# A change to a kernel

A Trainium2 kernel in raw Bass. Each change is traced through the code before it is run; then its result is given, and at the end why.

## The inputs

From the reference program:

~~~python
D_MODEL = 1024
BATCH = 1
SEQ = 256
DEPTH = 1
N_BRANCH = 4
BRANCH_WIDTH = 512
RWKV_HEADS = 8
RWKV_HEAD_DIM = BRANCH_WIDTH // RWKV_HEADS
RWKV_DECAY_RANK = 64
RWKV_ICL_RANK = 64
RWKV_VALUE_RANK = 32
RWKV_GATE_RANK = 128
RWKV_LNX_EPS = 64e-5
HGRN_HEADS = 4
HGRN_HEAD_DIM = BRANCH_WIDTH // HGRN_HEADS
MLSTM_HEADS = 4
MLSTM_HEAD_DIM = BRANCH_WIDTH // MLSTM_HEADS
CHUNK = 64
LRU_BLOCKS = 8
LRU_BLOCK_DIM = BRANCH_WIDTH // LRU_BLOCKS
LRU_C = 8.0
CONV_WIDTH = 4
N_EXPERTS = 32
TOP_K = 4
D_EXPERT = 1024
SWIGLU_LIMIT = 7.0
SWIGLU_ALPHA = 1.702
EXPERT_BLOCK = 128
D_PLE = 256
LN_EPS = 1e-5
NORM_EPS = 1e-6
DEEPNORM_ALPHA = (2 * DEPTH) ** 0.25
DEEPNORM_BETA = (8 * DEPTH) ** -0.25
RWKV_SPLITS = (BRANCH_WIDTH, BRANCH_WIDTH, BRANCH_WIDTH, RWKV_DECAY_RANK, RWKV_ICL_RANK, RWKV_GATE_RANK)
RWKV_COLS = 3 * BRANCH_WIDTH + RWKV_DECAY_RANK + RWKV_ICL_RANK + RWKV_GATE_RANK
HGRN_COLS = 4 * BRANCH_WIDTH
MLSTM_COLS = 4 * BRANCH_WIDTH + 2 * MLSTM_HEADS
def setup_inputs(seed=0):
    out = dict(first_inputs(seed))
    for name, value in second_inputs(seed + 1).items():
        if name != "x":
            out[name + "_2"] = value
    return out
def setup_inputs(seed=0):
    import zlib
    import numpy as np
    out = dict(_drawn_inputs(seed))
    spreads = {}
    factors = {'rwkv_w2': 2.7,
     'rwkv_lnx_b': 3.67,
     'mlstm_conv_b': 3.399,
     'mlstm_i_bias': 200.0,
     'lru_bx': 7.214,
     'lru_ba': 8.0,
     'expert_b_gu': 4.614,
     'expert_b_down': 3.439,
     'ev_a_q_norm_2': 8.0,
     'ev_a_k_norm_2': 8.0,
     'od_c_q_norm_2': 8.0,
     'od_c_k_norm_2': 8.0,
     'od_c_sinks_2': 8.0,
     'od_d_scale_2': 3.005}
    for name, (base, spread) in spreads.items():
        noise = np.random.default_rng([zlib.crc32(name.encode()), seed]).standard_normal(out[name].shape)
        drawn = base * np.exp(spread * noise) if base else spread * noise
        out[name] = jnp.asarray(drawn.astype(out[name].dtype))
    for name, factor in factors.items():
        out[name] = (out[name] * factor).astype(out[name].dtype)
    return out
~~~

## The kernel

This version passes the check below. Parts that the changes do not touch are left out, as marked.

~~~python
from contextlib import ExitStack
import numpy as np
import concourse.bass as bass
from concourse import mybir
F32 = mybir.dt.float32
ALU = mybir.AluOpType
ACT = mybir.ActivationFunctionType
AX = mybir.AxisListType
P = 128
T1 = 256
META = 16
T2 = T1 + META
D = 1024
DT = D // P
# ... lines 15 to 55 left out
    pairs = [(n, d) for n in range(4) for d in range(DT)]
# ... lines 57 to 171 left out
    def __init__(self, sem, count=0):
        self.sem, self.posts, self.takes, self.turn, self.turn_post = sem, count, count, None, None
# ... lines 174 to 176 left out
    def post(self):
        self.posts += 1
        return self.sem, 1
    def take(self, n=1):
        self.takes += n
        return self.sem, self._value(self.takes, self.turn)
    def posted(self):
        return self.sem, self._value(self.posts, self.turn_post)
# ... lines 185 to 210 left out
    def take(self, pe, n=1):
        chunk, place = divmod(self.at, CHUNK_TILES)
        slot = chunk % self.slots
        assert place + n <= CHUNK_TILES
        if place == 0:
            uses = chunk // self.slots + 1
            if self.turn is not None:
                uses = self.turn[0] * self.turn[1] + uses
            pe.wait_ge(self.loaded[slot], uses * 16)
            assert self.pending is None
            if chunk or self.turn is not None:
                self.pending = (chunk - 1) % self.slots
        self.at += n
        return self.ring[:, self.places[slot], place * P:(place + n) * P]
# ... lines 225 to 227 left out
    sem, count = K.spare.pop() if K.spare else (K.new_semaphore(name), 0)
# ... lines 229 to 232 left out
    K.counts = []
def matmul(K, out, lhsT, rhs, start, stop, signal=None):
    ins = K.nc.tensor.matmul(out, lhsT, rhs, start=start, stop=stop)
    if signal is not None:
        ins.then_inc(*signal.post())
    elif K.weights.pending is not None:
        ins.then_inc(K.weights.used[K.weights.pending], 1)
        K.weights.pending = None
    return ins
def stream_linear(K, pe, n_out, x, k_tiles, tokens, ready, free, banks=(0, 1, 2, 3), side=None, x_ready=None,
                  last_ready=None):
# ... lines 244 to 265 left out
        self.K, self.n, self.write, self.begun, self.written = K, n, write, 0, 0
        self.ready, self.free = Signal(K.new_semaphore(name + "_ready")), Signal(K.new_semaphore(name + "_free"))
    def tensor(self, pe, n=1):
        K = self.K
        for j in range(self.begun, self.begun + n):
            if j >= 2:
                pe.wait_ge(*self.free.take())
            for k in range(DT):
                matmul(K, K.bank[6 + j % 2][:, 0:T1], K.weights.take(pe), K.x[:, k, 0:T1], k == 0, k == DT - 1,
                       self.ready if k == DT - 1 else None)
        self.begun += n
        assert self.begun <= self.n
    def scalar(self, act, n=1):
        for j in range(self.written, self.written + n):
            act.wait_ge(*self.ready.take())
            self.write(act, j, self.K.bank[6 + j % 2][:, 0:T1]).then_inc(*self.free.post())
        self.written += n
# ... lines 283 to 287 left out
        self.K, self.out, self.begun = K, out, 0
        self.ready, self.free = Signal(K.new_semaphore(name + "_ready")), Signal(K.new_semaphore(name + "_free"))
    def tensor(self, pe, n=1):
        K = self.K
        for k in range(self.begun, self.begun + n):
            w = K.weights.take(pe, 4)
            for b in range(2):
                matmul(K, K.bank[6 + b][:, :], K.x[:, k, b * P:(b + 1) * P], w, k == 0, k == DT - 1, self.ready if k == DT - 1 else None)
        self.begun += n
        assert self.begun <= DT
    def scalar(self, act):
        for b in range(2):
            act.wait_ge(*self.ready.take())
            act.activation(self.out[:, b, :], self.K.bank[6 + b][:, :], ACT.Copy).then_inc(*self.free.post())
# ... lines 302 to 306 left out
        self.K = K
# ... lines 308 to 312 left out
        self.begun = self.gated = self.added = self.paused = 0
# ... lines 314 to 317 left out
    def tensor(self, pe, n=1):
        K = self.K
        for i in range(self.begun, self.begun + n):
            if i > self.paused:
                pe.wait_ge(*self.g_free.take())
            for k in range(DT):
                matmul(K, K.bank[6][:, 0:T1], K.weights.take(pe), K.x[:, k, 0:T1], k == 0, k == DT - 1, self.g_ready if k == DT - 1 else None)
            if i > self.paused:
                pe.wait_ge(*self.b_free.take())
            for k in range(WT):
                matmul(K, K.bank[7][:, 0:T1], K.weights.take(pe), K.y_branch[:, i // DT, k, :], k == 0, k == WT - 1,
                       self.b_ready if k == WT - 1 else None)
        self.begun += n
    def scalar(self, act, n=1):
        for i in range(self.gated, self.gated + n):
            act.wait_ge(*self.g_ready.take())
            if i >= 2:
                act.wait_ge(*self.p_free.take())
            act.activation(self.gate[:, i % 2, :], self.K.bank[6][:, 0:T1], ACT.Sigmoid).then_inc(*self.g_sb.post())
        self.gated += n
    def vector(self, dve, n=1):
        for i in range(self.added, self.added + n):
            branch, d = divmod(i, DT)
            dve.wait_ge(*self.g_sb.take())
            dve.wait_ge(*self.b_ready.take())
            dst = self.prod[:, i % 2, :] if branch else self.merged[:, d, :]
            dve.tensor_tensor(out=dst, in0=self.K.bank[7][:, 0:T1], in1=self.gate[:, i % 2, :], op=ALU.mult).then_inc(*self.b_free.post())
            dve.wait_ge(*self.b_free.posted())
            if branch:
                ins = dve.tensor_tensor(out=self.merged[:, d, :], in0=self.merged[:, d, :], in1=self.prod[:, i % 2, :], op=ALU.add)
            else:
                ins = dve.engine_nop()
            ins.then_inc(*self.p_free.post())
            dve.wait_ge(*self.p_free.posted())
        self.added += n
# ... lines 353 to 359 left out
    K.hgrn_q, K.hgrn_f, K.hgrn_v = sb("hgrn_q", [P, 4, T1]), sb("hgrn_f", [P, 4, T1]), sb("hgrn_v", [P, 2, W])
    K.hgrn_g = K.y_branch[:, 1]
    K.mlstm_z, K.mlstm_v = sb("mlstm_z", [P, 8, T1 + 3]), sb("mlstm_v", [P, 2, W])
    K.mlstm_o = K.y_branch[:, 2]
    K.lru_z, K.lru_gelu = sb("lru_z", [P, 4, T1 + 3]), K.y_branch[:, 3]
# ... lines 365 to 370 left out
    K.hgrn_in, K.hgrn_rows = Beside(K, "hg_z", 12, hgrn_write), RowsBeside(K, "hg_v", K.hgrn_v)
    K.mlstm_in, K.mlstm_rows = Beside(K, "ml_z", 12, mlstm_write), RowsBeside(K, "ml_v", K.mlstm_v)
    K.lru_in = Beside(K, "lr_z", 8, lru_write)
    K.gated = GatedBeside(K, st)
# ... lines 375 to 377 left out
    def then(ins):
        ins.then_inc(*chain.post())
        eng.wait_ge(*chain.posted())
    return then
class Norm:
    def __init__(self, K, st, name, x, out, lhsT, count, eps, mean=True, whole=False, banks=(4, 5)):
        self.K, self.x, self.out, self.lhsT, self.count, self.eps, self.mean, self.whole = \
# ... lines 385 to 390 left out
        self.rstd = st.enter_context(K.nc.sbuf_tensor(name + "_rstd", [P, cols], F32))
        self.given = new_signal(K, name + "_norm_given")
        self.summed = new_signal(K, name + "_norm_summed")
        self.var = new_signal(K, name + "_norm_var")
        self.root = new_signal(K, name + "_norm_root")
# ... lines 396 to 421 left out
    def dve(self, dve, chain, last, between=None):
        K, c = self.K, 1.0 / self.count
# ... lines 424 to 459 left out
    def __init__(self, K, st, name, x, mean_by, gather_by, spread_by, count, eps, banks=(4, 5)):
        self.K, self.x, self.mean_by, self.gather_by, self.spread_by, self.count, self.eps, self.banks = \
# ... lines 462 to 464 left out
        self.given, self.summed, self.squared, self.gathered, self.var, self.root, self.inverse, self.ready, self.chain = \
# ... lines 466 to 479 left out
    def spread(self, pe):
        pe.wait_ge(*self.inverse.take())
        for j in range(4):
            ins = self.K.nc.tensor.matmul(self.K.bank[self.banks[j // 2]][:, j % 2 * T1:j % 2 * T1 + T1], self.spread_by[0:HEAD_ROWS, j * P:(j + 1) * P],
                                          self.rows[:, :], start=True, stop=True)
        ins.then_inc(*self.ready.post())
    def scalar(self, act):
        act.wait_ge(*self.var.take())
        act.activation(self.rows[:, :], self.rows[:, :], ACT.Sqrt).then_inc(*self.root.post())
# ... lines 489 to 511 left out
        self.K, self.x, self.eps = K, x, eps
        self.mean_at, self.square_at = K.bank[mean_bank][:, 0:T1], K.bank[square_bank][:, 0:T1]
        self.sq = st.enter_context(K.nc.sbuf_tensor(name + "_squares", [P, DT, T1], F32, side="right"))
        self.rstd = st.enter_context(K.nc.sbuf_tensor(name + "_rstd", [P, T1], F32, side="right"))
        self.meaned, self.centred, self.squared, self.summed, self.var, self.root, self.inverse, self.scaled, self.ready = \
# ... lines 517 to 556 left out
        self.K, self.n, self.squares, self.gather_by, self.spread_by, self.count, self.sum_bank, self.banks = \
            K, n, squares, gather, spread, count, sum_bank, banks
        self.rows = st.enter_context(K.nc.sbuf_tensor(name + "_head_rms", [HEAD_ROWS, T2], F32))
        self.squared, self.gathered, self.var, self.root, self.inverse, self.ready, self.free, self.chain = \
# ... lines 561 to 567 left out
    def spread(self, pe, j):
        if j == 0:
            pe.wait_ge(*self.inverse.take())
        if j >= len(self.banks):
            pe.wait_ge(*self.free.take())
        self.K.nc.tensor.matmul(self.K.bank[self.banks[j % len(self.banks)]][:, 0:T2], self.spread_by[0:HEAD_ROWS, j * P:(j + 1) * P],
                                self.rows[:, :], start=True, stop=True).then_inc(*self.ready.post())
        if j == self.n - 1:
            pe.wait_ge(*self.free.take(len(self.banks)))
    def scalar(self, act):
        act.wait_ge(*self.var.take())
        act.activation(self.rows[:, :], self.rows[:, :], ACT.Sqrt).then_inc(*self.root.post())
    def vector(self, dve):
        self.variance(dve)
        self.invert(dve)
# ... lines 583 to 645 left out
    nc, block, bank, col = K.nc, K.block, K.bank, K.col
    T = T1
# ... lines 648 to 652 left out
        con = load_constants(K, st, "rwkv")
        gather, spread = sb("pair_gather", [P, 4 * HEAD_ROWS]), sb("pair_spread", [HEAD_ROWS, 4 * P])
# ... lines 655 to 661 left out
        beside, beside_rows = K.hgrn_in, K.hgrn_rows
        ops = sb("chunk_inputs", [P, 4, 4, T])
        at, rt, bt, kt = (ops[:, n, :, :] for n in range(4))
# ... lines 665 to 846 left out
    nc, block, bank = K.nc, K.block, K.bank
# ... lines 848 to 859 left out
    made, kept, turned, turned_sb, p0_ready, p0_sb, joined, joined_sb = (
        new_signal(K, "rwc_" + n) for n in ("products", "products_kept", "rows", "rows_sb", "p0", "p0_sb", "level", "level_sb"))
    w_ready, w_sb, u_ready, u_sb, s_ready, s_sb, y_ready, y_sb, chain = (
        new_signal(K, "rwc_" + n) for n in ("w", "w_sb", "u", "u_sb", "state", "state_sb", "y", "y_sb", "chain"))
    at, rt, bt, kt = (ops[:, n, :, :] for n in range(4))
# ... lines 865 to 1002 left out
        then = linker(dve, chain)
# ... lines 1004 to 1006 left out
        before, upto = con["rwkv_before"][:, 0:R], con["rwkv_before"][:, R:2 * R]
# ... lines 1008 to 1016 left out
        then(dve.tensor_tensor(out=xi[:, :, :], in0=m[:, :, :], in1=every(joins(len(RW_BLOCKS)), UNITS), op=ALU.mult))
# ... lines 1018 to 1052 left out
    nc, block, bank, col = K.nc, K.block, K.bank, K.col
    T = T1
# ... lines 1055 to 1058 left out
        con = load_constants(K, st, "hgrn")
        gather, spread = sb("head_gather", [P, 4 * HEAD_ROWS]), sb("head_spread", [HEAD_ROWS, 4 * P])
# ... lines 1061 to 1065 left out
        beside, beside_rows, gated = K.mlstm_in, K.mlstm_rows, K.gated
# ... lines 1067 to 1077 left out
        rms = RowsNorm(K, st, "hg", o[:, :, :], None, gather, spread, P, 1e-6)
# ... lines 1079 to 1205 left out
    nc, block, bank, col = K.nc, K.block, K.bank, K.col
    T = T1
# ... lines 1208 to 1211 left out
        con = load_constants(K, st, "mlstm")
        gather, spread = sb("head_gather", [P, 4 * HEAD_ROWS]), sb("head_spread", [HEAD_ROWS, 4 * P])
# ... lines 1214 to 1219 left out
        beside, gated = K.lru_in, K.gated
# ... lines 1221 to 1368 left out
def lru_branch(K):
    nc, block, bank, col = K.nc, K.block, K.bank, K.col
    T = T1
    y = K.y_branch[:, 3]
    with ExitStack() as st:
        def sb(name, shape):
            return st.enter_context(nc.sbuf_tensor("lru_" + name, shape, F32))
# ... lines 1376 to 1384 left out
        la, exps, var, root = (new_signal(K, "lr_" + n) for n in ("log_a", "exps", "one_minus", "root"))
# ... lines 1386 to 1446 left out
def merge_and_router(K):
    nc, block, bank, col = K.nc, K.block, K.bank, K.col
    T = T1
    with ExitStack() as st:
        def sb(name, shape):
            return st.enter_context(nc.sbuf_tensor("router_" + name, shape, F32, side="right"))
# ... lines 1453 to 1459 left out
        p_in, bd, before = sb("p", [P, 2, T]), sb("b_down", [NE, D]), sb("before", [P, P])
# ... lines 1461 to 1465 left out
        top, first, total = sb("top", [P, 2, 8]), sb("neg_first", [P, 2]), sb("total", [P, 2])
        sig, mixed = sb("ple_gate", [P, 2, T]), sb("ple", [P, 2, T])
        lg_ready, shifted, exps, gates_rows, turned, gates_ready = \
# ... lines 1469 to 1471 left out
        g_ready, g_free, p_ready, p_used, summed, b_ready, link = \
# ... lines 1473 to 1661 left out
def experts(K):
    nc, block, bank = K.nc, K.block, K.bank
    T, S, HW = T1, SLOTS_SMALL, D // 2
    with ExitStack() as st:
        def sb(name, shape):
            return st.enter_context(nc.sbuf_tensor("expert_" + name, shape, F32))
        bgu, slots_row, sel, pick, xs, xt = K.b_gu, K.slots, K.sel, K.pick, K.xs, K.xt
        sel_ready, pick_ready, gathered, xs_sb, xt_ready, xt_sb = K.sel_ready, K.pick_ready, K.gathered, K.xs_sb, K.xt_ready, K.xt_sb
        spread, spread_t = sb("spread_rows", [P, 2, 2, S]), sb("spread", [P, T])
# ... lines 1671 to 1714 left out
        def _(pe):
# ... lines 1716 to 1771 left out
            posted = [gathered, xt_ready, gate_ready, up_ready, ht_ready, y_ready, out_ready]
# ... lines 1773 to 1888 left out
def second_norm(K):
    nc, block, bank, col = K.nc, K.block, K.bank, K.col
    with ExitStack() as st:
# ... lines 1892 to 1895 left out
        turned, added = new_signal(K, "l2_turned"), new_signal(K, "l2_added")
# ... lines 1897 to 1934 left out
class RmsOfX:
    def __init__(self, K, ctx):
        self.K = K
        self.sq, self.rstd = (ctx.enter_context(K.nc.sbuf_tensor(n, s, F32)) for n, s in (("x_squares", [P, 2, T2]), ("x_rms", [P, T2])))
        self.squared, self.summed, self.var, self.root, self.inverse, self.hn_ready = \
# ... lines 1940 to 1955 left out
    def scalar(self, act):
        act.wait_ge(*self.var.take())
        act.activation(self.rstd[:, :], self.rstd[:, :], ACT.Sqrt).then_inc(*self.root.post())
    def gained(self, dve, gain, layer, xg, t0=0):
        for j in range(DT):
            dve.tensor_scalar(xg[:, j, :], self.K.x[:, j, t0:T2], self.K.col(gain, layer * DT + j), None, ALU.mult).then_inc(*self.hn_ready.post())
    def inverse_root(self, dve):
        dve.wait_ge(*self.summed.take(DT))
        dve.tensor_scalar(self.rstd[:, :], self.K.bank[6][:, 0:T2], 1.0 / D, 1e-6, ALU.mult, ALU.add).then_inc(*self.var.post())
        dve.wait_ge(*self.root.take())
        dve.reciprocal(self.rstd[:, :], self.rstd[:, :]).then_inc(*self.inverse.post())
        dve.wait_ge(*self.inverse.posted())
    def vector(self, dve, gain, layer, hn, t0=0):
        dve.wait_ge(*self.summed.take(DT))
        dve.tensor_scalar(self.rstd[:, :], self.K.bank[6][:, 0:T2], 1.0 / D, 1e-6, ALU.mult, ALU.add).then_inc(*self.var.post())
        dve.wait_ge(*self.root.take())
        dve.reciprocal(self.rstd[:, :], self.rstd[:, :]).then_inc(*self.inverse.post())
        dve.wait_ge(*self.inverse.posted())
# ... lines 1974 to 1979 stand in the diff
    T = T2 - t0
    name = f"{gain[:4]}_{layer}"
    with ExitStack() as st:
        def sb(n, shape):
            return st.enter_context(nc.sbuf_tensor(name + n, shape, F32))
        xg, h = sb("_x_gained", [P, DT, T]), sb("_h", [P, FFT, T])
        s, up = sb("_silu", [P, 2, T]), sb("_up", [P, 2, T])
        rms = K.rms
# ... lines 1988 to 2039 left out
class Attention:
# ... lines 2041 to 2051 left out
    def pairs(self):
# ... lines 2053 to 2056 left out
    def tensor(self, pe):
        K, nc, bank = self.K, self.K.nc, self.K.bank
        pairs = self.pairs()
        def scores(m):
            heads, qt = pairs[m]
            to = self.extent(qt)
            if m:
                pe.wait_ge(*self.s_read.take())
            for j, h in enumerate(heads):
                if h is None:
                    for t in range(4):
                        ins = nc.tensor.matmul(bank[0][:, 0:to], self.joint[0](t), self.joint[1](t), start=t == 0, stop=t == 3)
                else:
                    q0 = self.queries[qt][0]
                    ins = nc.tensor.matmul(bank[j][:, 0:to], self.q(h)[:, q0:q0 + P], self.k(h)[:, 0:to], start=True, stop=True)
            ins.then_inc(*self.s_ready.post())
# ... lines 2073 to 2082 left out
        def values(m):
# ... lines 2084 to 2089 left out
            if heads[0] is None:
                for t in range(4):
                    c = slice(32 * t, 32 * t + 32)
                    for kt, (k0, kn) in enumerate(KEYS[qt]):
                        right = self.pt[:, kt, c] if kt < full else self.pt_rest[0:kn, 0, c]
                        ins = nc.tensor.matmul(out[:, c], self.joint[2](t, kt)[0:kn, :], right, start=kt == 0, stop=kt == full)
            else:
                for kt, (k0, kn) in enumerate(KEYS[qt]):
                    for j, h in enumerate(heads):
                        right = self.pt[:, j * full + kt, :] if kt < full else self.pt_rest[0:kn, j, :]
# ... lines 2100 to 2114 stand in the diff
        pairs = self.pairs()
        def exponentials(m):
            heads, qt = pairs[m]
            b, to = m % 2, self.extent(qt)
            act.wait_ge(*self.max_ready.take())
            for j, h in enumerate(heads):
                last = j == len(heads) - 1 and self.sink is None
                act.activation(self.p[:, b, j, 0:to], self.s[:, j, 0:to], ACT.Exp, bias=self.mx[:, b, j:j + 1],
                               accum_out=self.total[:, b, j:j + 1]).then_inc(*(self.e_ready if last else self.exps).post())
            if self.sink is not None:
                act.activation(self.extra[:, b, :], self.extra[:, b, :], ACT.Exp).then_inc(*self.e_ready.post())
        def turned(m):
            heads, qt = pairs[m]
            full, rest, n = len(KEYS[qt]) - 1, KEYS[qt][-1][1], len(heads)
            act.wait_ge(*self.t_ready.take())
# ... lines 2130 to 2143 stand in the diff
        pairs = self.pairs()
        def masked(m):
            heads, qt = pairs[m]
# ... lines 2147 to 2169 left out
        def read_out(m):
            heads, qt = pairs[m]
            dve.wait_ge(*self.o_ready.take())
            if heads[0] is None:
                src = bank[4 + m % 2][:, 0:P].rearrange("p (t c) -> p t c", c=32)
                for r, c in ((0, 0), (64, 16)):
                    ins = dve.tensor_copy(self.out[r:r + 64, 0:4, 2 * P:T2], src[r:r + 64, :, c:c + 16])
            else:
                q0 = self.queries[qt][0]
# ... lines 2179 to 2214 stand in the diff
class Turned:
    def __init__(self, K, name, columns, tmp):
        self.K, self.columns, self.tmp, self.begun, self.written = K, columns, tmp, 0, 0
        self.ready, self.free = new_signal(K, name + "_turned"), new_signal(K, name + "_turned_sb")
        self.in_sb = columns.free.reader()
    def skip(self, n):
        self.in_sb.take(n)
    def tensor(self, pe, bank, wait):
        K = self.K
        pe.wait_ge(*self.in_sb.take())
        if wait:
            pe.wait_ge(*self.free.take())
        for t, (t0, tn) in enumerate(Q3):
            ins = K.nc.tensor.transpose(K.bank[bank][0:tn, t * P:(t + 1) * P], self.tmp[:, self.begun % 2, t0:t0 + tn], K.con["eye"][:, :])
        ins.then_inc(*self.ready.post())
        self.begun += 1
    def scalar(self, act, bank, out):
        act.wait_ge(*self.ready.take())
        act.activation(out[:, 0:2, :], self.K.bank[bank][:, 0:2 * P].rearrange("p (a f) -> p a f", a=2), ACT.Copy)
# ... lines 2234 to 2240 stand in the diff
        if n < 8:
            self.columns.tensor(pe, 6)
            self.rotation.tensor(pe, n)
        elif n < 16:
            if n == 9:
                pe.wait_ge(*self.rotation.read.take())
                self.turned.skip(16)
# ... lines 2248 to 2254 stand in the diff
            self.columns.scalar(act, 6)
        elif n < 16:
            if n > 8:
# ... lines 2258 to 2264 stand in the diff
            self.rotation.vector(dve, n)
class Rotation:
    def __init__(self, K, st, con, bqk, kept):
        self.K, self.con, self.bqk, self.kept = K, con, bqk, kept
        self.t1, self.t2 = (st.enter_context(K.nc.sbuf_tensor("ret_" + n, [P, T2], F32)) for n in ("cos_part", "sin_part"))
        self.ready, self.read, self.chain = (new_signal(K, "re_" + n) for n in ("turned", "turned_read", "rotated"))
    def tensor(self, pe, j):
        K = self.K
        if j == 0:
            pe.wait_ge(*self.kept)
        else:
            pe.wait_ge(*self.read.take())
        K.nc.tensor.matmul(K.bank[7][:, 0:T2], self.con["rot"][:, :], self.bqk[:, j, :], start=True, stop=True).then_inc(*self.ready.post())
    def vector(self, dve, j):
        con, q = self.con, self.bqk[:, j, :]
        then = linker(dve, self.chain)
        then(dve.tensor_tensor(out=self.t1[:, :], in0=q, in1=con["cos"][:, :], op=ALU.mult))
        dve.wait_ge(*self.ready.take())
        dve.tensor_tensor(out=self.t2[:, :], in0=self.K.bank[7][:, 0:T2], in1=con["sin"][:, :], op=ALU.mult).then_inc(*self.read.post())
        dve.wait_ge(*self.read.posted())
        then(dve.tensor_tensor(out=self.t1[:, :], in0=self.t1[:, :], in1=self.t2[:, :], op=ALU.add))
        scale = con["ret_q" if j < 4 else "ret_k"][:, (j % 4) * T2:(j % 4 + 1) * T2]
        then(dve.tensor_tensor(out=q, in0=self.t1[:, :], in1=scale, op=ALU.mult))
def even_mixer(K):
    nc, block, bank, col = K.nc, K.block, K.bank, K.col
    T = T2
    with ExitStack() as outer:
        def sb(st, name, shape):
            return st.enter_context(nc.sbuf_tensor("even_" + name, shape, F32))
# ... lines 2294 to 2298 left out
        with ExitStack() as st:
            con = load_constants(K, st, "even")
            score, gains = sb(st, "score", [P, 3, T]), sb(st, "gains", [P, 2])
# ... lines 2302 to 2306 left out
            aqk, av = sb(st, "aq_ak", [P, 8, T]), sb(st, "av", [P, 3, W])
            heads = HeadNorm(K, st, "ev", 8, y[:, 4:12], con["pair_gather"], con["pair_spread"], 64, 4, (5, 4))
            hn, tmp = sb(st, "hn", [P, DT, T]), sb(st, "turn", [P, 2, T])
            iw = sb(st, "iw", [P, 3, 8])
            last = sb(st, "last_queries", [P, 4, P])
            few_masked, few_spread = new_signal(K, "ev_last_mask"), new_signal(K, "ev_last_mask_spread")
            with ExitStack() as early:
                iq = sb(early, "iq_ik", [P, 5, T])
# ... lines 2315 to 2317 left out
            def write(act, j, src):
                if 5 <= j < 13:
                    act.activation(y[:, 4 + j - 5, :], src, ACT.Square).then_inc(*heads.squared.post())
                dst = iq[:, j, :] if j < 5 else aqk[:, j - 5, :] if j < 13 else tmp[:, (j - 13) % 2, :] if j < 17 else \
                    bqk[:, j - 17, :] if j < 25 else bg[:, j - 25, :] if j < 33 else tmp[:, (j - 33) % 2, :]
                return act.activation(dst, src, ACT.Copy)
            columns = Columns(K, "ev_z", hn, write)
# ... lines 2325 to 2334 stand in the diff
                def index_scores(n):
                    qt, h = divmod(n, 8)
                    if n >= 3:
                        pe.wait_ge(*ix_free.take())
                    rr = slice(64 * (h % 2), 64 * (h % 2) + 64)
                    q0, qn = Q3[qt]
                    to = attn.extent(qt)
# ... lines 2342 to 2380 stand in the diff
                pe.wait_ge(*turned.free.take())
# ... lines 2382 to 2401 stand in the diff
                    then(dve.tensor_scalar(iw[0:qn, qt, :], bank[5][0:qn, 8 * qt:8 * qt + 8], 8 ** -0.5 * 64 ** -0.5, None, ALU.mult))
                then(dve.memset(last[:, :, :], 0.0))
                n = 0
                for qt, (q0, qn) in enumerate(Q3):
                    to = attn.extent(qt)
                    s = score[0:qn, qt, 0:to]
                    for h in range(8):
# ... lines 2409 to 2411 left out
                        dve.wait_ge(*ix_free.posted())
# ... lines 2413 to 2415 left out
                for qt in (2, 0, 1):
# ... lines 2417 to 2427 left out
                    done = few_masked if qt == 2 else link
                    ins.then_inc(*done.post())
                    dve.wait_ge(*done.posted())
                heads.vector(dve)
# ... lines 2432 to 2443 stand in the diff
        retention(K, ret_mask, bqk, bg, bv, y)
def retention(K, con, bqk, bg, bv, y):
    nc, block, bank = K.nc, K.block, K.bank
    T = T2
    with ExitStack() as st:
        def sb(name, shape):
            return st.enter_context(nc.sbuf_tensor("ret_" + name, shape, F32))
# ... lines 2451 to 2460 left out
        def _(pe):
            def scores(h, jts):
                rr = slice(64 * (h % 2), 64 * (h % 2) + 64)
                for jt in jts:
                    j0, jn = Q3[jt]
                    ins = nc.tensor.matmul(bank[2 if jt == 2 else jt + 3 * (h % 2)][0:jn, j0:T], bqk[rr, 4 + h // 2, j0:j0 + jn], bqk[rr, h // 2, j0:T],
                                           start=True, stop=True)
                if 2 in jts:
                    ins.then_inc(*s_ready.post())
# ... lines 2470 to 2538 left out
def out_projection(K, name, y, n_in, t0=0, x_ready=None):
    block, bank = K.block, K.bank
    ready, free = new_signal(K, name + "_proj_ready"), new_signal(K, name + "_proj_free")
# ... lines 2542 to 2552 left out
    def _(dve):
        for j in range(DT):
            dve.wait_ge(*ready.take())
# ... lines 2556 to 2582 stand in the diff
    with ExitStack() as st:
        def sb(name, shape):
            return st.enter_context(nc.sbuf_tensor("odd_" + name, shape, F32))
# ... lines 2586 to 2589 left out
        y, hn = sb("y", [P, 8, T]), sb("hn", [P, DT, T])
        cqk, cv = sb("cq_ck", [P, 6, T]), sb("cv", [P, 3, P])
        PAD = 16
        dx, s0, s1 = sb("dx", [P, 4, PAD + T]), sb("window_a", [P, PAD + T]), sb("window_b", [P, PAD + T])
# ... lines 2594 to 2597 left out
        qk_ready, pool_ready, mix_ready, mix_free = (new_signal(K, "od_" + n) for n in ("qk_ready", "pooled", "mixed", "mixed_read"))
        normed_tile = (4, 5, 0, 1, 2, 3)
        v_banks = (2, 3, 4)
        def write(act, j, src):
# ... lines 2602 to 2605 left out
        columns = Columns(K, "od_z", hn, write)
# ... lines 2607 to 2613 left out
        def _(pe):
            def mix(j):
                pe.wait_ge(*pool_ready.take())
                if j >= 2:
# ... lines 2618 to 2624 stand in the diff
                    heads.gather(pe, j - 5)
                if j > 5:
                    mix(j - 6)
            for k in range(DT):
                w = K.weights.take(pe)
                for b, (t0, tn) in enumerate(Q3):
# ... lines 2631 to 2648 stand in the diff
                act.activation(cv[0:tn, b, :], bank[v_banks[b]][0:tn, 0:P], ACT.Copy).then_inc(*v_free.post())
            attn.scalar(act)
        @block.vector
        def _(dve):
            then = linker(dve, link)
# ... lines 2654 to 2660 stand in the diff
                src = dx[:, j, :]
                for step in range(j + 1):
# ... lines 2663 to 2667 left out
                dve.tensor_tensor(out=pooled[:, j, :], in0=pooled[:, j, :], in1=dx[:, j, PAD:PAD + T], op=ALU.subtract).then_inc(*pool_ready.post())
            for j in range(4):
                dve.wait_ge(*mix_ready.take())
                dve.tensor_scalar(y[:, 4 + j, :], bank[j % 2][:, 0:T], col("od_d_scale_2", j), None, ALU.mult).then_inc(*mix_free.post())
            heads.vector(dve)
            for j in range(6):
                tile = normed_tile[j]
                dve.scalar_tensor_tensor(out=cqk[:, tile, :], in0=cqk[:, tile, :], scalar=gains[:, tile // 4:tile // 4 + 1], in1=heads.spread_to(dve, j),
                                         op0=ALU.mult, op1=ALU.mult).then_inc(*heads.free.post())
# ... lines 2677 to 2685 left out
def build(nc, upto=len(STAGES)):
# ... lines 2687 to 2696 left out
    with ExitStack() as ctx:
        def sb(name, shape):
            return ctx.enter_context(nc.sbuf_tensor(name, shape, F32))
        sem = lambda name: ctx.enter_context(nc.semaphore(name))
# ... lines 2701 to 2716 left out
        with ExitStack() as first:
# ... lines 2718 to 2736 left out
            def right(name, shape, dtype=F32):
                return moe.enter_context(nc.sbuf_tensor(name, shape, dtype, side="right"))
# ... lines 2739 to 2776 left out
def layout(inputs):
    a = {k: np.asarray(v) for k, v in inputs.items()}
    kt = lambda w: w.reshape(-1, P, w.shape[-1]).transpose(1, 0, 2)
# ... lines 2780 to 2825 left out
~~~

## The check

Each version is built for the chip and then run in the instruction-level simulator with its race detector on. The run must end, and the outputs must be finite and agree with the reference within bounds. A version can fail by a data race, a semaphore race, a deadlock, NaN or inf, wrong values, a read of memory that it has not written, or a refusal by the build. The simulator fills memory that was never written with NaN and refuses most reads of bytes that still belong to an earlier tile.

## Change 1, to the kernel above

~~~diff
--- before.py
+++ after.py
@@ -1974,6 +1974,20 @@
         for j in range(DT):
             dve.scalar_tensor_tensor(out=hn[:, j, :], in0=self.K.x[:, j, t0:T2], scalar=self.K.col(gain, layer * DT + j), in1=self.rstd[:, t0:T2],
                                      op0=ALU.mult, op1=ALU.mult).then_inc(*self.hn_ready.post())
+    def vector_early(self, dve, gain, layer, xg, hn, columns, outs):
+        for j in range(DT):
+            dve.tensor_scalar(xg[:, j, :], self.K.x[:, j, :], self.K.col(gain, layer * DT + j), None, ALU.mult).then_inc(*self.hn_ready.post())
+            if j == 1:
+                dve.wait_ge(*self.summed.take(DT))
+                dve.tensor_scalar(self.rstd[:, :], self.K.bank[6][:, 0:T2], 1.0 / D, 1e-6, ALU.mult, ALU.add).then_inc(*self.var.post())
+        dve.wait_ge(*self.root.take())
+        dve.reciprocal(self.rstd[:, :], self.rstd[:, :]).then_inc(*self.inverse.post())
+        dve.wait_ge(*self.inverse.posted())
+        columns.vector(dve, 7, outs[0], self.rstd[:, :])
+        for j in range(DT):
+            dve.scalar_tensor_tensor(out=hn[:, j, :], in0=self.K.x[:, j, :], scalar=self.K.col(gain, layer * DT + j), in1=self.rstd[:, :],
+                                     op0=ALU.mult, op1=ALU.mult).then_inc(*self.hn_ready.post())
+        columns.vector(dve, 6, outs[1], self.rstd[:, :])
 def swiglu(K, gain, layer, first=False, last=False):
     nc, block, bank = K.nc, K.block, K.bank
     t0 = META if last else 0
@@ -2100,15 +2114,17 @@
                         ins = nc.tensor.matmul(out[64 * j:64 * j + 64, 0:P], self.v(h, kt)[0:kn, :], right, start=kt == 0, stop=kt == full)
             ins.then_inc(*self.o_ready.post())
         scores(0)
+        self.beside.tensor(pe, 0)
         scores(1)
         for m in range(len(pairs)):
-            if m + 2 < len(pairs):
+            if 0 < m < len(pairs) - 2:
                 scores(m + 2)
             turning(m)
-            self.beside.tensor(pe, 2 * m)
+            self.beside.tensor(pe, 2 * m + 1)
+            if m == 0:
+                scores(2)
             values(m)
-            if 2 * m + 1 < self.beside.turns:
-                self.beside.tensor(pe, 2 * m + 1)
+            self.beside.tensor(pe, 2 * m + 2)
         pe.wait_ge(*self.o_free.take(2))
     def scalar(self, act):
         K, bank = self.K, self.K.bank
@@ -2130,14 +2146,17 @@
             act.activation(flat(self.pt[:, 0:n * full, :]), bank[2][:, 0:n * full * P], ACT.Copy)
             act.activation(flat(self.pt_rest[0:rest, 0:n, :]), bank[3][0:rest, 0:n * P], ACT.Copy).then_inc(*self.pt_ready.post())
         exponentials(0)
+        self.beside.scalar(act, 0)
         exponentials(1)
         for m in range(len(pairs)):
             turned(m)
+            if m == 0:
+                self.beside.scalar(act, 1)
             if m + 2 < len(pairs):
                 exponentials(m + 2)
-            self.beside.scalar(act, 2 * m)
-            if 2 * m + 1 < self.beside.turns:
+            if m > 0:
                 self.beside.scalar(act, 2 * m + 1)
+            self.beside.scalar(act, 2 * m + 2)
     def vector(self, dve):
         K, bank = self.K, self.K.bank
         then = linker(dve, self.chain)
@@ -2179,36 +2198,46 @@
                 ins = dve.tensor_copy(self.out[:, heads[0] // 2, q0:q0 + P], bank[4 + m % 2][:, 0:P])
             ins.then_inc(*self.o_free.post())
         masked(0)
+        if self.joint is not None:
+            self.joint[3](dve, then)
         scaled(0)
+        self.beside.vector(dve, 0)
         masked(1)
         for m in range(len(pairs)):
             if m + 1 < len(pairs):
                 scaled(m + 1)
             if m + 2 < len(pairs):
                 masked(m + 2)
-            self.beside.vector(dve, 2 * m)
+            self.beside.vector(dve, 2 * m + 1)
             read_out(m)
-            if 2 * m + 1 < self.beside.turns:
-                self.beside.vector(dve, 2 * m + 1)
+            self.beside.vector(dve, 2 * m + 2)
 class Columns:
     def __init__(self, K, name, x, write):
-        self.K, self.x, self.write, self.begun, self.written, self.seen, self.last_use = K, x, write, 0, 0, 0, {}
+        self.K, self.x, self.write, self.begun, self.written, self.seen, self.group_in = K, x, write, 0, 2, 0, {}
         self.ready, self.free = new_signal(K, name + "_ready"), new_signal(K, name + "_free")
-    def tensor(self, pe, bank, first=None):
+        self.early = Signal(self.ready.sem, self.ready.start)
+    def tensor(self, pe, bank, first=None, x=None):
         K = self.K
-        if bank in self.last_use:
-            self.until(pe, self.last_use[bank] + 1)
-        self.last_use[bank] = self.begun
+        x = self.x if x is None else x
+        if bank in self.group_in:
+            self.until(pe, self.group_in[bank] + 1)
+        self.group_in[bank] = self.begun
         for k in range(DT):
             if first is not None:
                 pe.wait_ge(*first.take())
-            matmul(K, K.bank[bank][:, 0:T2], K.weights.take(pe), self.x[:, k, :], k == 0, k == DT - 1, self.ready if k == DT - 1 else None)
+            matmul(K, K.bank[bank][:, 0:T2], K.weights.take(pe), x[:, k, :], k == 0, k == DT - 1, self.ready if k == DT - 1 else None)
         self.begun += 1
     def until(self, pe, n):
         if n > self.seen:
             pe.wait_ge(*self.free.take(n - self.seen))
             self.seen = n
+    def vector(self, dve, bank, out, factor):
+        dve.wait_ge(*self.early.take())
+        dve.tensor_tensor(out=out, in0=self.K.bank[bank][:, 0:T2], in1=factor, op=ALU.mult).then_inc(*self.free.post())
     def scalar(self, act, bank):
+        if self.written == 2:
+            act.wait_ge(self.free.sem, self.free.start + 2)
+            self.ready.take(2)
         act.wait_ge(*self.ready.take())
         self.write(act, self.written, self.K.bank[bank][:, 0:T2]).then_inc(*self.free.post())
         self.written += 1
@@ -2234,7 +2263,6 @@
         act.activation(out[0:T2 - 2 * P, 2, :], self.K.bank[bank][0:T2 - 2 * P, 2 * P:3 * P], ACT.Copy).then_inc(*self.free.post())
         self.written += 1
 class EvenBeside:
-    turns = 17
     def __init__(self, K, columns, turned, rotation, bv):
         self.K, self.columns, self.turned, self.rotation, self.bv = K, columns, turned, rotation, bv
     def tensor(self, pe, n):
@@ -2248,7 +2276,7 @@
             if n > 8:
                 self.turned.tensor(pe, 7, n > 9)
             self.columns.tensor(pe, 6)
-        else:
+        elif n == 16:
             self.turned.tensor(pe, 7, True)
     def scalar(self, act, n):
         if n < 8:
@@ -2258,7 +2286,7 @@
                 j = n - 9
                 self.turned.scalar(act, 7, self.bv[:, :, j * P:(j + 1) * P])
             self.columns.scalar(act, 6)
-        else:
+        elif n == 16:
             self.turned.scalar(act, 7, self.bv[:, :, 7 * P:8 * P])
     def vector(self, dve, n):
         if n < 8:
@@ -2325,10 +2353,17 @@
             turned = Turned(K, "ev_v", columns, tmp)
             turned.skip(13)
             rotation = Rotation(K, st, ret_con, bqk, (columns.free.sem, columns.free.start + 25))
+            def last_queries(dve, then):
+                dve.wait_ge(*few_spread.take())
+                then(dve.tensor_copy(score[:, 2, :], bank[3][:, 0:T]))
+                dve.wait_ge(*heads.free.posted())
+                for h in range(8):
+                    rr = slice(64 * (h % 2), 64 * (h % 2) + 64)
+                    then(dve.tensor_copy(last[rr, h // 2, 16 * h:16 * h + 16], aqk[rr, h // 2, 2 * P:T]))
             attn = Attention(K, st, "dsa", lambda h: aqk[64 * (h % 2):64 * (h % 2) + 64, h // 2, :],
                              lambda h: aqk[64 * (h % 2):64 * (h % 2) + 64, 4 + h // 2, :],
                              lambda h, kt: av[:, kt, 64 * h:64 * h + 64], lambda qt: score[:, qt, :], y,
-                             joint=(lambda t: last[:, t, :], lambda t: aqk[:, 4 + t, :], lambda t, kt: av[:, kt, t * P:(t + 1) * P]),
+                             joint=(lambda t: last[:, t, :], lambda t: aqk[:, 4 + t, :], lambda t, kt: av[:, kt, t * P:(t + 1) * P], last_queries),
                              beside=EvenBeside(K, columns, turned, rotation, bv))
             @block.tensor
             def _(pe):
@@ -2342,39 +2377,42 @@
                     nc.tensor.matmul(bank[n % 3][0:qn, 0:to], iq[rr, h // 2, q0:q0 + qn], iq[rr, 4, 0:to], start=True, stop=True)\
                       .then_inc(*ix_ready.post())
                 for j in range(5):
-                    columns.tensor(pe, 6 + j % 2, first=K.rms.hn_ready if j == 0 else None)
+                    columns.tensor(pe, 7 - j % 2, first=K.rms.hn_ready if j in (0, 2) else None, x=aqk if j < 2 else None)
                 pe.wait_ge(K.small_loaded, loads)
                 for qt, (q0, qn) in enumerate(Q3):
                     for k in range(DT):
                         ins = nc.tensor.matmul(bank[5][0:qn, 8 * qt:8 * qt + 8], hn[:, k, q0:q0 + qn], wiw[:, k, :],
                                                start=k == 0, stop=k == DT - 1)
                 ins.then_inc(*iw_ready.post())
-                columns.tensor(pe, 6 + 5 % 2)
+                columns.tensor(pe, 7 - 5 % 2)
                 columns.until(pe, 5)
                 for j in range(6, 13):
                     for n in range(3 * (j - 6), 3 * (j - 5)):
                         index_scores(n)
-                    columns.tensor(pe, 6 + j % 2)
+                    columns.tensor(pe, 7 - j % 2)
                     heads.gather(pe, j - 6)
                 for n in range(21, 24):
                     index_scores(n)
                 for j in range(13, 17):
-                    columns.tensor(pe, 6 + j % 2)
+                    columns.tensor(pe, 7 - j % 2)
                     if j == 13:
                         heads.gather(pe, 7)
                         pe.wait_ge(*ix_free.take(3))
                     else:
                         turned.tensor(pe, 3, j > 14)
-                columns.tensor(pe, 6 + 17 % 2)
+                columns.tensor(pe, 7 - 17 % 2)
                 turned.tensor(pe, 3, True)
                 for j in range(18, 25):
-                    columns.tensor(pe, 6 + j % 2)
-                pe.wait_ge(*turned.free.take())
-                pe.wait_ge(*few_masked.take())
-                nc.tensor.matmul(bank[3][:, 0:T], con["repeat"][0:T - 2 * P, :], score[0:T - 2 * P, 2, :], start=True, stop=True)\
-                  .then_inc(*few_spread.post())
-                for j in range(8):
-                    heads.spread(pe, j)
+                    columns.tensor(pe, 7 - j % 2)
+                    if j == 19:
+                        pe.wait_ge(*turned.free.take())
+                    if j >= 20 and j < 24:
+                        heads.spread(pe, 2 * (j - 20))
+                        heads.spread(pe, 2 * (j - 20) + 1)
+                    if j == 23:
+                        pe.wait_ge(*few_masked.take())
+                        nc.tensor.matmul(bank[3][:, 0:T], con["repeat"][0:T - 2 * P, :], score[0:T - 2 * P, 2, :], start=True, stop=True)\
+                          .then_inc(*few_spread.post())
                 pe.wait_ge(*qk_ready.take())
                 attn.tensor(pe)
                 columns.until(pe, 41)
@@ -2382,20 +2420,21 @@
             @block.scalar
             def _(act):
                 K.rms.scalar(act)
-                for j in range(13):
-                    columns.scalar(act, 6 + j % 2)
+                for j in range(2, 13):
+                    columns.scalar(act, 7 - j % 2)
                 for j in range(13, 18):
-                    columns.scalar(act, 6 + j % 2)
+                    columns.scalar(act, 7 - j % 2)
                     if j > 13:
                         turned.scalar(act, 3, av[:, :, (j - 14) * P:(j - 13) * P])
                 for j in range(18, 25):
-                    columns.scalar(act, 6 + j % 2)
-                heads.scalar(act)
+                    columns.scalar(act, 7 - j % 2)
+                    if j == 19:
+                        heads.scalar(act)
                 attn.scalar(act)
             @block.vector
             def _(dve):
                 then = linker(dve, link)
-                K.rms.vector(dve, "mix_norm_2", 0, hn)
+                K.rms.vector_early(dve, "mix_norm_2", 0, aqk, hn, columns, (iq[:, 0, :], iq[:, 1, :]))
                 dve.wait_ge(K.small_loaded, loads)
                 dve.wait_ge(*iw_ready.take())
                 for qt, (q0, qn) in enumerate(Q3):
@@ -2432,12 +2471,6 @@
                 for j in range(8):
                     dve.scalar_tensor_tensor(out=aqk[:, j, :], in0=aqk[:, j, :], scalar=gains[:, j // 4:j // 4 + 1], in1=heads.spread_to(dve, j),
                                              op0=ALU.mult, op1=ALU.mult).then_inc(*heads.free.post())
-                dve.wait_ge(*few_spread.take())
-                then(dve.tensor_copy(score[:, 2, :], bank[3][:, 0:T]))
-                dve.wait_ge(*heads.free.posted())
-                for h in range(8):
-                    rr = slice(64 * (h % 2), 64 * (h % 2) + 64)
-                    dve.tensor_copy(last[rr, h // 2, 16 * h:16 * h + 16], aqk[rr, h // 2, 2 * P:T])
                 dve.drain().then_inc(*qk_ready.post())
                 attn.vector(dve)
         end_stage(K)
@@ -2556,27 +2589,27 @@
             dve.tensor_tensor(out=K.x[:, j, t0:T2], in0=K.x[:, j, t0:T2], in1=bank[j % 4][:, 0:T2 - t0], op=ALU.add).then_inc(*free.post())
     end_stage(K)
 class OddBeside:
-    turns = 16
     def __init__(self, K, y):
-        self.K, self.y = K, y
+        self.K, self.y, self.begun, self.added = K, y, 0, 0
         self.ready, self.free = new_signal(K, "od_part_ready"), new_signal(K, "od_part_read")
-    def tensor(self, pe, n):
-        K = self.K
-        j, second = divmod(n, 2)
-        if second:
-            return
+    def next(self, pe):
+        K, j = self.K, self.begun
         if j >= 2:
             pe.wait_ge(*self.free.take())
         for k in range(4):
             matmul(K, K.bank[6 + j % 2][:, 0:T1], K.weights.take(pe), self.y[:, 4 + k, META:T2], k == 0, k == 3, self.ready if k == 3 else None)
+        self.begun += 1
+    def tensor(self, pe, n):
+        if n == 0 or n % 2 and self.begun < DT:
+            self.next(pe)
     def scalar(self, act, n):
         pass
     def vector(self, dve, n):
-        K = self.K
-        j, second = divmod(n, 2)
-        if second:
+        K, j = self.K, self.added
+        if (n == 0 or n % 2) and j < DT:
             dve.wait_ge(*self.ready.take())
             dve.tensor_tensor(out=K.x[:, j, META:T2], in0=K.x[:, j, META:T2], in1=K.bank[6 + j % 2][:, 0:T1], op=ALU.add).then_inc(*self.free.post())
+            self.added += 1
 def odd_mixer(K):
     nc, block, bank, col = K.nc, K.block, K.bank, K.col
     T = T2
@@ -2618,7 +2651,7 @@
                     pe.wait_ge(*mix_free.take())
                 nc.tensor.matmul(bank[j % 2][:, 0:T], dmix[:, j, :], pooled[:, j, :], start=True, stop=True).then_inc(*mix_ready.post())
             for j in range(10):
-                columns.tensor(pe, 6 + j % 2, first=K.rms.hn_ready if j == 0 else None)
+                columns.tensor(pe, 7 - j % 2, first=K.rms.hn_ready if j in (0, 2) else None, x=y if j < 2 else None)
                 if j == 4:
                     pe.wait_ge(K.small_loaded, loads)
                 if j > 4:
@@ -2631,18 +2664,23 @@
                     matmul(K, bank[v_banks[b]][0:tn, 0:P], hn[:, k, t0:t0 + tn], w, k == 0, k == DT - 1, v_ready if k == DT - 1 else None)
                 if k == 1:
                     heads.gather(pe, 5)
-            pe.wait_ge(*mix_free.take(2))
-            for j in range(6):
-                heads.spread(pe, j)
+                if k == 4:
+                    pe.wait_ge(*mix_free.take(2))
+                    heads.spread(pe, 0)
+                if k > 4:
+                    heads.spread(pe, k - 4)
+            heads.spread(pe, 4)
+            heads.spread(pe, 5)
             columns.until(pe, 10)
+            beside.next(pe)
             pe.wait_ge(*v_free.take(3))
             pe.wait_ge(*qk_ready.take())
             attn.tensor(pe)
         @block.scalar
         def _(act):
             K.rms.scalar(act)
-            for j in range(10):
-                columns.scalar(act, 6 + j % 2)
+            for j in range(2, 10):
+                columns.scalar(act, 7 - j % 2)
             heads.scalar(act)
             for b, (t0, tn) in enumerate(Q3):
                 act.wait_ge(*v_ready.take())
@@ -2654,7 +2692,7 @@
             for t in (s0, s1):
                 then(dve.memset(t[:, 0:PAD], 0.0))
             then(dve.memset(dx[:, :, 0:PAD], 0.0))
-            K.rms.vector(dve, "mix_norm_2", 1, hn)
+            K.rms.vector_early(dve, "mix_norm_2", 1, y, hn, columns, tuple(dx[:, j, PAD:PAD + T] for j in range(2)))
             dve.wait_ge(K.small_loaded, loads)
             for j in range(4):
                 dve.wait_ge(*z_sb.take())
~~~

### Trace

1. Diff inventory.
 - `RmsOfX.vector_early`: DVE writes `xg`, posts `hn_ready` 8+8, reads bank 6, drains banks 7 and 6 into `outs`.
 - `Attention.tensor/scalar/vector`: beside turns move to 0, 2m+1, 2m+2; `scores(2)` moves after `turning(0)`; `joint[3]` is called after `masked(0)`.
 - `Columns`: `written` starts at 2, `group_in`, `early`, `x=`, `vector`.
 - `EvenBeside`: `turns` gone, `n == 16` explicit.
 - `even_mixer`: `last_queries` closure; bank 7 - j%2; `xg` = `aqk`; head spreads and the mask spread (bank 3) interleaved with columns 20..23; `heads.scalar` after column 19.
 - `OddBeside`: counters `begun`, `added`, method `next`.
 - `odd_mixer`: same early scheme with `y` and `dx`; spreads inside the v loop.

2. `hn_ready` counts. PE column 0 takes 8, column 1 takes none, column 2 takes 8. DVE posts 8 for `xg`, 8 for `hn`. Column 1 reads the same `xg` after the first eight. The numbers match in both mixers.

3. Can column 1 overwrite bank 6 while it holds the sum of squares? DVE reads bank 6 after xg tile 1 and before xg tile 2. PE passes column 0, k=2 only after `hn_ready` 3, which a later instruction of the same FIFO engine posts on completion. Column 0 itself writes bank 7. The read is finished before column 1.

4. `ready` and `free` values (start = 0). PE posts ready 1, 2. DVE waits `early` 1, drains bank 7, posts free 1; writes `hn`; waits 2, drains bank 6, posts free 2. PE column 2 (bank 7) waits free 1, column 3 (bank 6) waits free 2. ACT waits free 2, skips two, then waits ready 3. Could a wait on free 1 or 2 be met by ACT? No: ACT increments only after free has reached 2. The increments are ordered. `self.free.start` is already used by the passing `Rotation` argument, so the attribute exists.

5. Deadlock at the start? Column 1 needs only `xg`; column 2 needs `hn` and free 1, both posted before DVE waits for ready 2. ACT performs the `Sqrt` in `K.rms.scalar` first. It flows.

6. `xg` lifetime. In the even mixer ACT overwrites `aqk` tile 0 at column 5, after ready 6, so PE has completed columns 0 and 1. Odd `y` writes come from DVE after `pool_ready`/`mix_ready` work. `xg` is [P, 8, T2] in both cases, matching tiles 0..7. `rstd` is read after `inverse.posted()`. Scaling after the product is exact algebra, since `rstd` varies only with the token on the free axis.

7. `iq[:, 0:2]` now come from DVE. Index scores follow `columns.until(pe, 5)`: free 5 implies free 2. In the odd mixer `dx` tiles 0, 1 come from DVE, and the pool loop waits on `z_sb`. If ACT's `write` posted `z_sb`, two posts would be missing. Neither its definition nor `write`'s body is printed; `columns.free.reader()` exists for this use. This stays undecided and carries some risk.

8. Bank parity. Column 24 goes to bank 7, column 23 to bank 6. Beside column 25 uses bank 6 after `until(24)`. Rotation 0 uses bank 7 after free 25, meaning ACT has drained column 24. Both banks are free.

9. Interleaved heads, even. PE at 19 waits the fourth `turned.free`, posted by ACT at j=17. At 20 `spread(0)` waits `inverse`: DVE needs ACT's root, ACT needs ready 20 (column 19, issued) and `var`. Column 21 in bank 6 needs free 20, posted before `heads.scalar`. Column 22 needs free 21, after `heads.scalar`; DVE gives var without anything later from PE. `spread(2)` waits DVE's first product. `spread(7)` at 23 waits the last two frees. Then `few_masked`, posted before `heads.vector`. There is no cycle.

10. Earlier `heads.scalar` weakens an order: DVE rotation 0 reads `bqk[:, 0, :]` before `ready`. That is column 17, written before ACT's head root, for which DVE waited. For rotation 1 on, DVE has waited rotation 0's `ready`, which follows free 25. Every tile is ordered.

11. `last_queries`. DVE waits `few_spread`, copies bank 3 over `score[:, 2, :]`, waits its own head products, fills `last`. Who reads `last`? The joint pair's scores. `scores(2)` needs `s_read` of pair 1, which follows this closure; with the joint pair at index 2 or later the order holds. `pairs()` is left out, so its index is not printed. Bank 3 is next written by `turning(0)`; its wait is left out too, but the probability rows that it turns come from `scaled(0)`, issued after the copy.

12. Attention by hand, 9 pairs (old turns 17). PE: scores 0, turn 0, scores 1; m=0: turning 0, turn 1, scores 2, values 0, turn 2; m=1: scores 3, turning 1, turn 3; m=6 issues scores 8; m=8 reaches turns 17, 18, which do nothing. ACT: exp 0, turn 0, exp 1, turned 0, turn 1, exp 2, turn 2. DVE: masked 0, closure, scaled 0, turn 0, masked 1, scaled 1, masked 2, turn 1, read_out 0. Is there a cycle at m=0? PE turn 1 waits free 26 (ACT turn 0) and rotation read 1 (DVE turn 0), neither needing scores 2. ACT exp 2 waits masked 2, which needs scores 2, issued once PE passes turn 1. None. A middle trip, m=4: turn 9 waits free 34 from ACT turn 8, which comes after exp 5; scores 5 was issued at m=3. That moves too.

13. Buffer reuse. `exponentials(m+2)` still follows `turned(m)`, so `p[:, b]` has been read. `turning(m+1)` still follows `values(m)`. `masked(m+2)` follows `scaled(m+1)`, so single `s` has been read by the exponentials. Rotation reads: seven takes plus one at n=9 equal eight posts.

14. `OddBeside`. PE: tile 0 before attention, n=0 tile 1, n=1,3,5,7,9,11 tiles 2..7. DVE: n=0 tile 0, n=1,3,...,13 tiles 1..7, eight in all. Tile 2 waits free 1 from DVE turn 0, which needs only scores 0; tile 3 waits free 2 from turn 1. Bank 6 for tile 0 is clear after `until(pe, 10)`. `y[:, 4:8]` is final, because PE has waited every `mix_free`. Weight takes keep their order.

15. Odd spreads. At k=4 PE waits `mix_free` (banks 0, 1), then `inverse`. `gather(5)` was at k=1, ACT's `heads.scalar` follows column 9, and DVE needs mixes issued by j=9. The v groups in banks 2, 3, 4 stay open; the head banks are not printed, but the retained `mix_free` wait before spreading fits 0 and 1. `spread(5)` takes the last two frees. No knot appears.

16. `vector_early` reads `K.x` before waiting for `summed`. `gained` is written the same way, yet what `end_stage` orders is left out. New operands are legal: DVE has at most one PSUM input and an SBUF output each time.

17. Weighing. No printed line yields a fault. The riskiest new access is column 1's write to bank 6, closed by `hn_ready` being posted after the DVE read; next is `last`, closed by `s_read` before `scores(2)`. Residual doubt lies in `z_sb`, the pair order and rounding in the index scores. The forecast is a pass.

Verdict before the run: it passes the check (chance of passing: 82 in 100).

### Result

The version passed the check.

## Why change 1 passed

A near version failed with a data race:

~~~text
PsumBankConflict: PSUM bank conflict (core 0): PE WRITE(bank6) and the earlier DVE READ(bank6) both use PSUM bank 6, partitions 0-31, and nothing orders them: the earlier instruction is DVE instruction #1133 and engine PE is only synchronized with DVE instructions through #1131.
Prior Instruction I-6686 : DVE TensorScalarPtr wait:S[x_summed]>=16 out=[dt.float32@x_rms_set:[[272, 128], [1, 272]]] in=[dt.float32@bank6_set:[[512, 128], [1, 272]], 0.0009765625, 0.000001] op0=AluOpType.mult reverse0=False op1=AluOpType.add reverse1=False apply_transpose=False is_tensor_scalar_addr=False is_scalar_tensor_tensor=False is_tensor_tensor_scan=False negate_second_output=False  update:S[x_var]++1
[cut]
~~~

From that version to this one (the hunks that bear on the fault; 4 others are left out):

~~~diff
--- before.py
+++ after.py
@@ -1984,9 +1984,9 @@
         dve.reciprocal(self.rstd[:, :], self.rstd[:, :]).then_inc(*self.inverse.post())
         dve.wait_ge(*self.inverse.posted())
-        columns.vector(dve, 6, outs[0], self.rstd[:, :])
+        columns.vector(dve, 7, outs[0], self.rstd[:, :])
         for j in range(DT):
             dve.scalar_tensor_tensor(out=hn[:, j, :], in0=self.K.x[:, j, :], scalar=self.K.col(gain, layer * DT + j), in1=self.rstd[:, :],
                                      op0=ALU.mult, op1=ALU.mult).then_inc(*self.hn_ready.post())
-        columns.vector(dve, 7, outs[1], self.rstd[:, :])
+        columns.vector(dve, 6, outs[1], self.rstd[:, :])
 def swiglu(K, gain, layer, first=False, last=False):
     nc, block, bank = K.nc, K.block, K.bank
@@ -2214,12 +2214,13 @@
 class Columns:
     def __init__(self, K, name, x, write):
-        self.K, self.x, self.write, self.begun, self.written, self.seen, self.last_use = K, x, write, 0, 0, 0, {}
+        self.K, self.x, self.write, self.begun, self.written, self.seen, self.group_in = K, x, write, 0, 2, 0, {}
         self.ready, self.free = new_signal(K, name + "_ready"), new_signal(K, name + "_free")
+        self.early = Signal(self.ready.sem, self.ready.start)
     def tensor(self, pe, bank, first=None, x=None):
         K = self.K
         x = self.x if x is None else x
-        if bank in self.last_use:
-            self.until(pe, self.last_use[bank] + 1)
-        self.last_use[bank] = self.begun
+        if bank in self.group_in:
+            self.until(pe, self.group_in[bank] + 1)
+        self.group_in[bank] = self.begun
         for k in range(DT):
             if first is not None:
@@ -2232,10 +2233,10 @@
             self.seen = n
     def vector(self, dve, bank, out, factor):
-        dve.wait_ge(*self.ready.take())
+        dve.wait_ge(*self.early.take())
         dve.tensor_tensor(out=out, in0=self.K.bank[bank][:, 0:T2], in1=factor, op=ALU.mult).then_inc(*self.free.post())
-        self.written += 1
     def scalar(self, act, bank):
         if self.written == 2:
             act.wait_ge(self.free.sem, self.free.start + 2)
+            self.ready.take(2)
         act.wait_ge(*self.ready.take())
         self.write(act, self.written, self.K.bank[bank][:, 0:T2]).then_inc(*self.free.post())
@@ -2376,7 +2377,6 @@
                     nc.tensor.matmul(bank[n % 3][0:qn, 0:to], iq[rr, h // 2, q0:q0 + qn], iq[rr, 4, 0:to], start=True, stop=True)\
                       .then_inc(*ix_ready.post())
-                pe.wait_ge(*K.rms.var.posted())
                 for j in range(5):
-                    columns.tensor(pe, 6 + j % 2, first=K.rms.hn_ready if j in (0, 2) else None, x=aqk if j < 2 else None)
+                    columns.tensor(pe, 7 - j % 2, first=K.rms.hn_ready if j in (0, 2) else None, x=aqk if j < 2 else None)
                 pe.wait_ge(K.small_loaded, loads)
                 for qt, (q0, qn) in enumerate(Q3):
@@ -2651,7 +2651,6 @@
                     pe.wait_ge(*mix_free.take())
                 nc.tensor.matmul(bank[j % 2][:, 0:T], dmix[:, j, :], pooled[:, j, :], start=True, stop=True).then_inc(*mix_ready.post())
-            pe.wait_ge(*K.rms.var.posted())
             for j in range(10):
-                columns.tensor(pe, 6 + j % 2, first=K.rms.hn_ready if j in (0, 2) else None, x=y if j < 2 else None)
+                columns.tensor(pe, 7 - j % 2, first=K.rms.hn_ready if j in (0, 2) else None, x=y if j < 2 else None)
                 if j == 4:
                     pe.wait_ge(K.small_loaded, loads)
~~~

The easiest place to break is bank 6. `K.rms` leaves the sum of squares there, and DVE reads it inside `vector_early` only after the second `xg` tile.

Here column 0 goes to bank 7 (`7 - j % 2`). Column 1 is the first to write bank 6, after column 0 has taken eight `hn_ready` posts. The third post comes from a product that DVE issues after its bank 6 read. VectorE's queue is strict FIFO by the Trainium skill's PSUM page, so PE is then ordered behind the read.

The near version put column 0 in bank 6 (`6 + j % 2`), relying on `pe.wait_ge(*K.rms.var.posted())`. `posted()` returns the count when it is called, and the tensor block is written before the vector block. The wait therefore likely asked only for posts of an earlier use; `x_summed>=16`, twice DT, shows that this was the second use. The message has PE synchronized only through #1131 while the read is #1133. That fits column 0 having taken only the first `xg` post, though the PE instruction is cut off.

The same build order makes `early` necessary. A shared `ready` would give ACT the first counts and DVE the late ones. The near version still had `dve.wait_ge(*self.ready.take())`, but its message reports only the bank 6 race, so this second fault is read from the code and not shown by a run.

The deciding rule, two engines on one bank and partitions need an order, comes from the message and the PSUM page.

On a chip. No chip run of this version is shown, and a pass in the simulator leaves that open.

The trace in hindsight. The forecast was right. Step 3 decided it: "DVE reads bank 6 after xg tile 1 and before xg tile 2", with column 0 in bank 7. Step 4 supports it with the `free` and `ready` counts. Recounted: PE takes 8 plus 8 `hn_ready`; nine pairs reach turns 17 and 18; `OddBeside` makes eight tiles on both engines.

Step 7 left `z_sb` open, step 11 the place of the joint pair and the wait of `turning`; step 15 guessed "the last two frees" without the printed `banks`, and step 16 left `end_stage` open. The pass shows that none of these fails in this run. It does not show their lines. The trace did not say why DVE needs its own `early` counter, namely that the ACT block takes its counts first.

To carry over. When a matmul group is moved ahead of a norm, find which bank still holds the norm's sum and which numbered post follows its read; a wait built from `posted()` counts only the posts already made when it is called.
